# A change to a kernel

A Trainium2 kernel in raw Bass. Each change is traced through the code before it is run; then its result is given, and at the end why.

## The inputs

From the reference program:

~~~python
D_MODEL = 1024
BATCH = 1
SEQ = 512
DEPTH = 1
HEAD_DIM = 64
N_HEADS = 8
N_KV_HEADS = 2
GROUP = N_HEADS // N_KV_HEADS
WINDOW = 128
BLOCK = 128
ATTN_SCALE = HEAD_DIM ** -0.5
ATTN_WIDTH = N_HEADS * HEAD_DIM
KV_WIDTH = N_KV_HEADS * HEAD_DIM
CONV_GROUPS = 8
CONV_WIDTH = CONV_GROUPS * 64
CONV_K = 3
IN_WIDTH = ATTN_WIDTH + 2 * KV_WIDTH + 3 * CONV_WIDTH + 2 * D_MODEL
D_FF = 2816
FFN_CONV_K = 3
NORM_EPS = 1e-5
DEPTH_2 = 2
CHUNK = 64
MIX_WIDTH = D_MODEL
ATT_HEADS = 8
ATT_HEAD_DIM = 64
ATT_WIDTH = ATT_HEADS * ATT_HEAD_DIM
LEFT_CHUNKS = 8
BAND = (LEFT_CHUNKS + 1) * CHUNK
REL_CLIP = 256
RET_HEADS = 4
RET_HEAD_DIM = 128
RET_WIDTH = RET_HEADS * RET_HEAD_DIM
SPLIT_WIDTHS = (ATT_WIDTH, ATT_WIDTH, ATT_WIDTH, ATT_WIDTH,
                RET_WIDTH, RET_WIDTH, RET_WIDTH, RET_WIDTH)
IN_WIDTH_2 = sum(SPLIT_WIDTHS)
EPS = 1e-6
ROPE_BASE = 10000.0
NEG_INF = -1e30
_drawn_inputs = setup_inputs
def setup_inputs(seed=0):
    out = dict(first_inputs(seed))
    for name, value in second_inputs(seed + 1).items():
        if name != "x":
            out[name + "_2"] = value
    return out
def setup_inputs(seed=0):
    import zlib
    import numpy as np
    out = dict(_drawn_inputs(seed))
    spreads = {}
    factors = {'sinks': 7.599, 'ffn_norm': 2.922, 'rel_bias_2': 8.0, 'final_gain_2': 2.867}
    for name, (base, spread) in spreads.items():
        noise = np.random.default_rng([zlib.crc32(name.encode()), seed]).standard_normal(out[name].shape)
        drawn = base * np.exp(spread * noise) if base else spread * noise
        out[name] = __import__('jax').numpy.asarray(drawn.astype(out[name].dtype))
    for name, factor in factors.items():
        out[name] = (out[name] * factor).astype(out[name].dtype)
    return out
~~~

## The kernel

This version passes the check below. Parts that the changes do not touch are left out, as marked.

~~~python
from contextlib import ExitStack
import numpy as np
import concourse.bass as bass
from concourse import mybir
F32 = mybir.dt.float32
F32R = mybir.dt.float32r
I32 = mybir.dt.int32
ALU = mybir.AluOpType
ACT = mybir.ActivationFunctionType
P = 128
SEQ = 512
NB = SEQ // P
D = 1024
KT = D // P
D_FF = 2816
FT = D_FF // P
BAND = 639
MASKED = -1e30
NO_MAX = -3e38
EPS1, EPS2 = 1e-5, 1e-6
RET_HEADS, RET_DIM = 4, 128
FF_PASSES = FT // 2
IN1, BRANCH, OUT1, UP, DOWN = 0, 34, 42, 50, 94
IN2, OUT2, LAYER_UNITS = 116, 148, 40
UNITS = IN2 + 2 * LAYER_UNITS
LAYERS = 2
IN1_TILES = [0, 1, 2, 3, 4, 5, 6, 7, 10, 11, 14, 15, 8, 9, 12, 13, 16, 17] + list(range(18, 34))
IN2_PANELS = [256 * i for i in list(range(6)) + list(range(8, 14)) + [6, 7, 14, 15]]
DOWN_ORDER = [0, 2, 1, 3, 4, 6, 5, 7]
ATT2 = 22
SPREAD_SLOTS = (9, 13, 17)
ATT1 = 20
C_MIX, C_BIN, C_FFN, C_FIN, C_GAIN, C_FGAIN, C_CONV = 0, 8, 42, 50, 58, 74, 82
N_COLS = 94
def emptied(u):
    return u + 1 if u < DOWN else u - IN2 + DOWN + 8 + 1
def shape_constants():
    c = np.arange(SEQ)[None, :]
    p = np.arange(P)[:, None]
    table = np.zeros((P, RET_HEADS * SEQ + 2), np.float32)
    for h in range(RET_HEADS):
        log_g = np.log1p(-(2.0 ** (-5.0 - h)))
        decay = np.exp(np.abs(c - p) * log_g) * RET_DIM ** -0.5
        decay[(p >= 64) & (c < 64)] = 0.0
        table[:, h * SEQ:(h + 1) * SEQ] = decay
    inv = 1.0 / (np.float32(10000.0) ** np.linspace(0.0, 1.0, 64, dtype=np.float32))
    table[:, RET_HEADS * SEQ] = np.concatenate([inv, inv]).astype(np.float32)
    table[:, RET_HEADS * SEQ + 1] = np.where(np.arange(P) < 64, -1.0, 1.0)
    return table
def two_pi_parts(scale):
    rest, parts = 2 * np.pi * scale, []
    for _ in range(5):
        unit = 2.0 ** (np.floor(np.log2(rest)) - 8)
        part = np.floor(rest / unit) * unit
        parts.append(float(part))
        rest -= part
    return parts
# ... lines 58 to 61 left out
):
    constants = nc.inline_tensor(shape_constants(), name="shape_constants")
    constants = constants if isinstance(constants, bass.AP) else constants.ap()
    band_rows = nc.dram_tensor("band_rows", (16, BAND + 1), F32, kind="Internal").ap()
    base = (nc.sbuf_base + 63) // 64 * 64
    K = 1024
    placed = [base]
    def keep(name, shape, dt):
        size = int(np.prod(shape[1:])) * 4
        t = nc.alloc_sbuf_tensor_at(name, shape, dt, offset=placed[0])
        placed[0] += (size + 31) // 32 * 32
        return t
    ident = keep("ident", [P, P], F32)
# ... lines 75 to 84 left out
    factor = keep("factor", [P, SEQ], F32)
# ... lines 86 to 105 left out
    def at(name, shape, dt, kb):
        size = int(np.prod(shape[1:])) * 4
        end = region + int(kb * K) + size
        assert end <= 229344, (name, end - 229344)
        return nc.alloc_sbuf_tensor_at(name, shape, dt, offset=region + int(kb * K))
# ... lines 111 to 153 left out
    straight = at("straight", [P, SEQ], F32, 76)
    swapped = at("swapped", [P, SEQ], F32, 78)
    gate2 = at("gate2", [P, 4, SEQ], F32, 80)
    decayed = at("decayed", [P, 2, SEQ], F32, 88)
    y_hi = at("y_hi", [P, KT, SEQ], F32R, 8)
    y_lo = at("y_lo", [P, KT, SEQ], F32R, 52)
    angle = at("angle", [P, SEQ], F32, 88)
    gained = at("gained", [P, 2, SEQ], F32, 88)
    turns_i = nc.alloc_sbuf_tensor_at("turns_i", [P, SEQ], I32, offset=squares_at)
    turns_f = nc.alloc_sbuf_tensor_at("turns_f", [P, SEQ], F32, offset=squares_at + 4 * SEQ)
    out_rows = at("out_rows", [P, NB, D], F32, 28)
    scaled = at("scaled", [P, 2, SEQ], F32, 44)
    main = [nc.alloc_psum_tensor(f"main{i}", [P, SEQ], F32) for i in range(4)]
    aux = [nc.alloc_psum_tensor(f"aux{i}", [P, SEQ], F32) for i in range(4)]
    def soft1(i, half, n):
        return (soft1_pair[:, i % 3, half, 0:n] if i % 3 < 2 else squares[:, 0, half * 256:half * 256 + n])
    def soft2(i, half, n):
        return soft2_pair[:, i % 3, half, 0:n] if i % 3 < 2 else squares[:, half, 0:n]
    def sem(name):
        return nc.alloc_semaphore(name)
    x_loaded = [sem(f"x_loaded{i}") for i in range(4)]
    mix_loaded = sem("mix_loaded")
    vec_loaded = sem("vec_loaded")
    raw_loaded = [sem("raw_loaded0"), sem("raw_loaded1")]
    bias_loaded = sem("bias_loaded")
    band_stored = sem("band_stored")
    rel_loaded = sem("rel_loaded")
    const_loaded = sem("const_loaded")
    out_stored = sem("out_stored")
    hi_ready = sem("hi_ready")
    lo_ready = sem("lo_ready")
    unit_done = sem("unit_done")
    bank_empty = sem("bank_empty")
    ident_ready = sem("ident_ready")
    vec_turned = sem("vec_turned")
    cols_ready = sem("cols_ready")
    x_turned = sem("x_turned")
# ... lines 191 to 215 left out
    probs_ready = sem("probs_ready")
    probs_turned = sem("probs_turned")
    turned_ready = sem("turned_ready")
    mixed = sem("mixed")
    mixed_read = sem("mixed_read")
# ... lines 221 to 260 left out
        def __init__(self, engine, semaphore):
            self.engine, self.semaphore, self.n = engine, semaphore, 0
            self.counts = {}
        def then(self, instruction):
            self.n += 1
            instruction.then_inc(self.semaphore, 1)
        def settle(self):
            self.engine.wait_ge(self.semaphore, self.counts.get(self.n, self.n))
        def enter_pass(self, passes_before, per_pass):
            self.first = self.n
            self.counts = {self.n + j: self.engine.snap(passes_before * per_pass + (self.n + j))
                           for j in range(1, per_pass + 1)}
        def leave_loop(self, passes):
            self.n, self.counts = self.first + passes * (self.n - self.first), {}
    def snapped(engine, values):
        return [v if isinstance(v, int) else engine.snap(v) for v in values]
    def pass_taps(j, i):
        return taps[:].rearrange("p (j g i c) -> p j g i c", j=3, g=2, c=2)[:, j, :, bass.ds(i, 1), :]\
            .rearrange("p j g i c -> p j g (i c)")
    def tile_rows(w, k0, kn, c0, cn):
        return w[k0 * P:(k0 + kn) * P, c0:c0 + cn].rearrange("(k p) c -> p k c", p=P)
    def first_slot(u):
        return 2 * (u - ATT1)
    def att_step(i):
        return i // NB, i % NB
# ... lines 286 to 288 left out
    def _(sp):
        def panel(n, first, second):
            if n >= 2:
                sp.wait_ge(lo_ready, 2 * n - 2)
            load(n % 2, first, second)
        def load(slot, first, second):
            sp.dma_start(raw[:, slot, 0:4, :], first).then_inc(raw_loaded[slot], 16)
            sp.dma_start(raw[:, slot, 4:8, :], second).then_inc(raw_loaded[slot], 16)
        def projection(n, w, c0):
            panel(n, tile_rows(w, 0, 4, c0, 256), tile_rows(w, 4, 4, c0, 256))
        def x_chunk(c):
            sp.dma_start(x_rows[:, :, 256 * c:256 * c + 256],
                         x[0, :, 256 * c:256 * c + 256].rearrange("(b p) d -> p b d", p=P))\
                .then_inc(x_loaded[c], 16)
# ... lines 303 to 360 left out
        for b in range(NB):
            sp.wait_ge(out_ready, b + 1)
            sp.dma_start(out[0, b * P:(b + 1) * P, :], out_rows[:, b, :]).then_inc(out_stored, 16)
        sp.wait_ge(out_stored, 16 * NB)
    @block.tensor
    def _(pe):
        def products(u, bank, rows, right_hi, right_lo, first, last, waits=None):
            for j, r in enumerate(rows):
                if waits:
                    waits(j)
                hi, lo = w_hi[:, u % 4, r, :], w_lo[:, u % 4, r, :]
                pe.matmul(bank, hi, right_hi[j], start=first and j == 0, stop=False)
                pe.matmul(bank, hi, right_lo[j], start=False, stop=False)
                done = pe.matmul(bank, lo, right_hi[j], start=False, stop=last and j == len(rows) - 1)
            return done
        def operands_wait(u):
            pe.wait_ge(lo_ready, u + 1)
            if u >= 4:
                pe.wait_ge(bank_empty, emptied(u - 4))
        def project(u, phase, order=tuple(range(KT)), middle=None, hi=x_hi, lo=x_lo, ready=x_ready,
                    wait=False):
            operands_wait(u)
            bank = main[u % 4][:]
            def tile_wait(j):
                if wait:
                    pe.wait_ge(ready, KT * phase + j + 1)
            for part in range(2):
                some = order[4 * part:4 * part + 4]
                done = products(u, bank, some, [hi[:, k, :] for k in some], [lo[:, k, :] for k in some],
                                part == 0, part == 1, lambda j, part=part: tile_wait(4 * part + j))
                if part == 0 and middle:
                    middle()
            done.then_inc(unit_done, 1)
        def sum_tokens(column, *squared):
            for b in range(NB):
                for j, tile in enumerate(squared):
                    done = pe.matmul(aux[3][:, column + b:column + b + 1], tile[:, b * P:(b + 1) * P],
                                     mean[:, 0:1], start=j == 0, stop=j == len(squared) - 1)
            return done
        def sum_norm(count, norms=1):
            pe.wait_ge(sq_added, count)
            if norms == 2:
                pe.wait_ge(final_added, KT)
            for which in range(norms):
                done = sum_tokens(NB * which, sum_sq[:, which, :])
            done.then_inc(norm_summed, 1)
        def spread_diagonal():
            pe.matmul(aux[3][:], ones[:], diag_hi[:].rearrange("p b s -> p (b s)"),
                      start=True, stop=False)
            return pe.matmul(aux[3][:], ones[:], diag_lo[:].rearrange("p b s -> p (b s)"),
                             start=False, stop=True)
        def spread_factor(index):
            pe.wait_ge(diagonal_ready, index + 1)
            if index == 3:
                pe.wait_ge(factor_ready, 3)
            spread_diagonal().then_inc(factor_spread, 1)
        def turn_v(source, index, bank):
            for b in range(NB):
                done = pe.transpose(bank[:, b * P:(b + 1) * P], source[:, b * P:(b + 1) * P], ident[:])
            done.then_inc(v_turned, 1)
        def mix(i, step, blocks, value, turned):
            pe.wait_ge(turned_ready, 2 * i + 2)
            if i >= 1:
                pe.wait_ge(mixed_read, i)
            for j, kb in enumerate(blocks):
                for half in range(2):
                    rows = slice(64 * half, 64 * half + 64)
                    done = pe.matmul(aux[3][rows, 0:P], value(kb, half),
                                     turned[:, half, j * P:(j + 1) * P],
                                     start=j == 0, stop=j == len(blocks) - 1)
            done.then_inc(mixed, 1)
        def turn(i, half, n, soft):
            pe.wait_ge(probs_ready, 2 * i + half + 1)
            if 2 * i + half >= 1:
                pe.wait_ge(turned_ready, 2 * i + half)
            for j in range(n):
                done = pe.transpose(aux[2][:, j * P:(j + 1) * P],
                                    soft(i, half, n * P)[:, j * P:(j + 1) * P], ident[:])
            done.then_inc(probs_turned, 1)
        def score(i, query, key, n):
            for half in range(2):
                if i >= 1:
                    pe.wait_ge(peaked, 2 * i - 1 + half)
                rows = slice(64 * half, 64 * half + 64)
                pe.matmul(aux[half][:, 0:n * P], query[rows], key[rows], start=True, stop=True)\
                    .then_inc(scored, 1)
        def attention_slot(s, first, blocks, query, key, value, soft, turned):
            if 3 <= s < 19:
                mix(first + s - 3, s - 3, blocks(s - 3), value(s - 3), turned)
            if 2 <= s < 18:
                turn(first + s - 2, 0, len(blocks(s - 2)), soft)
            if s < 16:
                score(first + s, query(s), key(s), len(blocks(s)))
            if 2 <= s < 18:
                turn(first + s - 2, 1, len(blocks(s - 2)), soft)
        pe.wait_ge(ident_ready, 1)
        pe.wait_ge(mix_loaded, 16)
        pe.transpose(aux[3][:, 0:KT], vec_rows[0:KT, :], ident[0:KT, 0:KT]).then_inc(vec_turned, 1)
        def turn_x(k):
            pe.wait_ge(x_loaded[k // 2], 16)
            if k == 3:
                pe.wait_ge(cols_ready, 1)
            if k >= 4:
                pe.wait_ge(h_ready, k - 3)
            for b in range(NB):
                done = pe.transpose(aux[k % 4][:, b * P:(b + 1) * P], x_rows[:, b, k * P:(k + 1) * P],
                                    ident[:])
            done.then_inc(x_turned, 1)
        turn_x(0)
        turn_x(1)
        for k in range(KT):
            if k + 2 < KT:
                turn_x(k + 2)
# ... lines 474 to 492 left out
        def slot1(s):
            attention_slot(s, 0, blocks1, query1, key1, value1, soft1, turned1)
# ... lines 495 to 525 left out
        with pe.Fori(1, FF_PASSES) as i:
            weights = snapped(pe, [4 * i + UP + part + 1 for part in range(4)])
            banks = snapped(pe, [4 * i + UP + part - 3 for part in range(4)])
            for part in range(4):
                u = UP + part
                pe.wait_ge(lo_ready, weights[part])
                pe.wait_ge(bank_empty, banks[part])
                products(u, main[u % 4][:], range(KT), [x_hi[:, k, :] for k in range(KT)],
                         [x_lo[:, k, :] for k in range(KT)], True, True).then_inc(unit_done, 1)
        for u in range(DOWN, IN2):
            panel, c = divmod(u - DOWN, 2)
            pe.wait_ge(lo_ready, u + 1)
            for j in (2 * panel, 2 * panel + 1):
                half, k = j // 11, 2 * (j % 11)
                if half == 1 and k == 0 and c == 0:
                    pe.wait_ge(bank_empty, emptied(DOWN - 1))
                pe.wait_ge(g_ready, k + 2)
                for ch in range(2):
# ... lines 544 to 552 left out
        for layer in range(LAYERS):
            u0 = IN2 + LAYER_UNITS * layer
            def slot2(s, layer=layer):
                attention_slot(s, 16 + 16 * layer, blocks2, query2, key2, value2, soft2, turned2)
            def ret_mix(r, layer=layer):
                n = 16 * layer + r
                head, j = divmod(r, NB)
                pe.wait_ge(ret_decayed, n + 1)
                if j == 0:
                    if n:
                        pe.wait_ge(ret_read, 4 * layer + head)
                    pe.wait_ge(v_ready, 1 + 8 * layer + 4 + head + 1)
                pe.matmul(aux[2][:, j * P:SEQ], rv[:, j, head * P:(head + 1) * P],
                          decayed[:, r % 2, 0:SEQ - j * P], start=j == 0, stop=j == NB - 1,
                          skip_group_check=True).then_inc(ret_mixed, 1)
# ... lines 568 to 588 left out
            for i in range(32):
                u = u0 + i
                def slot(s, i=i, layer=layer):
                    if s % 2 == 0 and 9 <= s // 2 <= 12 or s % 2 == 0 and 21 <= s // 2 <= 24:
                        t = s // 2 - 9 if s // 2 <= 12 else s // 2 - 21 + 4
                        pe.wait_ge(bank_empty, emptied(u0 + s // 2 - 1))
                        if t == 4:
                            pe.wait_ge(mixed_read, 16 * (layer + 2))
# ... lines 597 to 608 left out
                def middle(i=i, layer=layer):
                    slot(2 * i)
                    if i == 1 and layer == 1:
                        sum_norm(4 * KT)
                    if i == 2 and layer == 1:
                        spread_factor(4)
                    if i == 3 and layer == 0:
                        spread_factor(3)
# ... lines 617 to 623 left out
                def spread_last(layer=layer):
                    pe.wait_ge(ret_diagonal, 4 * layer + RET_HEADS)
                    spread_diagonal().then_inc(ret_spread, 1)
# ... lines 627 to 646 left out
    def _(act):
# ... lines 648 to 650 left out
        def preload(function):
            act.activation(unused[:], ident[:, 0:1], function)
        act.wait_ge(ident_ready, 1)
        preload(ACT.Copy)
        def split(u, loaded=None, done=None):
            if u >= UNITS:
                return
            n = u // 2
            act.wait_ge(raw_loaded[n % 2], 32 * (n // 2 + 1) if loaded is None else loaded)
            if u >= 4:
                act.wait_ge(unit_done, u - 3 if done is None else done)
            act.activation(w_hi[:, u % 4, :, :], raw[:, n % 2, :, (u % 2) * P:(u % 2 + 1) * P],
                           ACT.Copy).then_inc(hi_ready, 1)
        def input_tile(n, k, gain):
            act.activation(x_hi[:, k, :], h[:, k, :], ACT.Copy, scale=gain).then_inc(x_hi_ready, 1)
            square(n, k)
        def square(n, k, two=False):
            last_use = n if n % KT == 0 else n - 1
            if last_use >= 1:
                act.wait_ge(sq_added, last_use)
            if two:
                if n > 2 * KT + 1:
                    act.wait_ge(final_added, n - 2 * KT - 1)
                act.activation(gained[:, n % 2, :], h[:, k, :], ACT.Square,
                               scale=cols[:, C_FIN + k:C_FIN + k + 1])
            act.activation(squares[:, n % 2, :], h[:, k, :], ACT.Square)\
                .then_inc(sq_ready, 1)
        def norm_root(index, norms):
            act.wait_ge(norm_inverted, index + 1)
            act.activation(r_tok[:, 0:norms, :], r_tok[:, 0:norms, :], ACT.Sqrt).then_inc(root_ready, 1)
        def spread(index, target):
            act.wait_ge(factor_spread, index + 1)
            act.activation(target[:], aux[3][:], ACT.Copy).then_inc(factor_ready, 1)
        def exps(i, n, soft, sink=None):
            for half in range(2):
                act.wait_ge(peak_ready, 2 * i + half + 1)
                negative = neg_peak[:, i % 2, half:half + 1]
                if sink is not None:
                    head = sink + half
                    act.activation(sink_exp[:, i % 2, half:half + 1], sink_cols[:, head:head + 1],
                                   ACT.Exp, bias=negative)
                block = soft(i, half, n * P)
                act.activation(block, block, ACT.Exp, bias=negative,
                               accum_out=total[:, i % 2, half:half + 1]).then_inc(exp_ready, 1)
        def copy_turned(i, half, n, turned):
            act.wait_ge(probs_turned, 2 * i + half + 1)
            if i >= 1:
                act.wait_ge(mixed, i)
            act.activation(turned[:, half, 0:n * P], aux[2][:, 0:n * P], ACT.Copy)\
                .then_inc(turned_ready, 1)
        def attention_slot(s, first, blocks, soft, turned, sink):
            if 2 <= s < 18:
                copy_turned(first + s - 2, 0, blocks(s - 2), turned)
            if s < 16:
                exps(first + s, blocks(s), soft, sink(s))
            if 2 <= s < 18:
                copy_turned(first + s - 2, 1, blocks(s - 2), turned)
        act.wait_ge(cols_ready, 1)
        for k in range(KT):
            act.wait_ge(h_ready, k + 1)
            act.activation(x_hi[:, k, :], h[:, k, :], ACT.Copy, scale=cols[:, C_MIX + k:C_MIX + k + 1])\
                .then_inc(x_hi_ready, 1)
            if k == 0:
                split(0)
                split(1)
            square(k, k)
            if k in (4, 6):
                split(k // 2)
        act.wait_ge(cols_ready, 2)
        split(4)
        norm_root(0, 1)
        spread(0, factor)
        blocks1 = lambda s: min(s % NB + 1, 2)
        def slot1(s):
            attention_slot(s, 0, blocks1, soft1, turned1, lambda s: 2 * (s // NB))
        def attn_round(t):
            act.wait_ge(mixed_read, 4 * t + 4)
            act.activation(attn_hi[:, t, :], q1[:, t, :], ACT.Copy).then_inc(attn_hi_ready, 1)
        for u in range(IN1, BRANCH):
            tile = IN1_TILES[u]
# ... lines 731 to 737 left out
            if u < 6:
                act.wait_ge(bank_empty, u + 1)
                row = q1[:, u, :] if u < 4 else k_raw[:] if u == 4 else v_raw[:]
                if u == 4:
# ... lines 742 to 750 left out
            if u == 7:
                act.wait_ge(v_turned, 1)
                turned_v = aux[3][:].rearrange("p (b g d) -> p b g d", b=NB, g=2)
                act.activation(v_rows[:], turned_v, ACT.Copy).then_inc(v_ready, 1)
            if u in (10, 11, 16, 17):
                act.wait_ge(bank_empty, u + 1)
                act.activation(cx[:, u % 2, :], cx[:, u % 2, :], ACT.Identity, bias=bias)\
                    .then_inc(biased, 1)
            if u in (11, 12, 17, 18):
                t = (11, 12, 17, 18).index(u)
                act.wait_ge(conv_made, t + 1)
                act.activation(conv_hi[:, t, :], conv_f[:], ACT.Copy).then_inc(conv_hi_ready, 1)
            if u - ATT1 in (3, 5, 7, 9):
                attn_round((u - ATT1 - 3) // 2)
        def open_gates(m):
            act.wait_ge(bank_empty, 18 + 8 + m + 1)
            for g in range(2):
                tile = 8 * g + m
                done = act.activation(gates[:, tile, :], gates[:, tile, :], ACT.Sigmoid,
                                      bias=cols[:, C_BIN + 18 + tile:C_BIN + 19 + tile])
            done.then_inc(gate_ready, 1)
        open_gates(0)
        for u in range(BRANCH, OUT1):
# ... lines 774 to 778 left out
            act.wait_ge(merge_made, m + 1)
            act.activation(merged_hi[:, m, :], gates[:, m, :], ACT.Copy).then_inc(merged_hi_ready, 1)
        for u in range(OUT1, UP):
            m = u - OUT1
            act.wait_ge(unit_done, u + 1)
            split(u + 4)
            act.wait_ge(bank_empty, u + 1)
            input_tile(KT + m, m, cols[:, C_FFN + m:C_FFN + m + 1])
        norm_root(1, 1)
        def finish_gate(part, count):
            target = gate_y[:, part, :]
            act.wait_ge(up_made, count)
            act.activation(target, target, ACT.Silu).then_inc(silu_ready, 1)
        def finish_value(part, k, count):
            act.wait_ge(g_made, count)
            act.activation(g_hi[:, bass.ds(k, 1), :].rearrange("p k s -> p (k s)"), val_y[:, part, :],
                           ACT.Copy).then_inc(g_hi_ready, 1)
        def feed_forward(i, first):
            units = snapped(act, [4 * i + UP + j for j in range(5)])
            panels = snapped(act, [32 * i + 32 * ((UP + 4 + 2 * j) // 4 + 1) for j in range(2)])
# ... lines 799 to 804 left out
            for part in range(4):
# ... lines 806 to 808 left out
                if first and part == 0:
                    spread(1, factor)
                act.wait_ge(bank_empty, units[part + 1])
                if not first:
                    act.wait_ge(g_made if part < 2 else g_ready, (before, now)[part % 2])
# ... lines 814 to 833 left out
        for u in range(DOWN, IN2):
# ... lines 835 to 842 left out
            if panel in (5, 10):
                n0 = (0 if panel == 5 else 4) + 2 * c
                for n in (n0, n0 + 1):
                    k = DOWN_ORDER[n]
                    act.wait_ge(bank_empty, DOWN + n + 1)
                    act.activation(x_hi[:, k, :], h[:, k, :], ACT.Copy, scale=gg[:, k:k + 1])\
                        .then_inc(x_hi_ready, 1)
# ... lines 850 to 854 left out
        for layer in range(LAYERS):
            u0 = IN2 + LAYER_UNITS * layer
            def slot2(s, layer=layer):
                attention_slot(s, 16 + 16 * layer, blocks2, soft2, turned2, lambda s: None)
            def ret_norm(head, layer=layer):
                act.wait_ge(ret_read, 4 * layer + head + 1)
                act.activation(squares[:, head % 2, :], rq[:, head, :], ACT.Square)\
                    .then_inc(ret_squared, 1)
            def ret_root(head, layer=layer):
                act.wait_ge(ret_inverted, 4 * layer + head + 1)
                act.activation(r_tok[:, 0, :], r_tok[:, 0, :], ACT.Sqrt).then_inc(ret_root_ready, 1)
            def slot(s, layer=layer):
                if ATT2 <= s < ATT2 + 19:
                    slot2(s - ATT2)
                r = s - 43
                if 4 <= r <= 16 and r % 4 == 0:
                    ret_norm(r // 4 - 1)
                if r >= 7 and (r - 7) % 4 == 0:
                    ret_root((r - 7) // 4)
# ... lines 874 to 881 left out
            for i in range(32):
# ... lines 883 to 890 left out
                if 13 <= i < 21:
                    act.wait_ge(bank_empty, emptied(u - 1))
                    if layer or i > 13:
                        act.wait_ge(rotated, 8 * layer + i - 13)
# ... lines 895 to 908 left out
                if i >= 24:
                    n = 8 * layer + i - 24
                    act.wait_ge(bank_empty, emptied(u))
                    act.activation(gate2[:, u % 4, :], gate2[:, u % 4, :], ACT.Silu)\
                        .then_inc(silu_ready, 1)
# ... lines 914 to 918 left out
            act.wait_ge(y_made, 8 * layer + 8)
            act.activation(y_hi[:, 7, :], gate2[:, (u0 + 31) % 4, :], ACT.Copy).then_inc(y_hi_ready, 1)
            split(u0 + 35)
            if layer == LAYERS - 1:
                preload(ACT.Sqrt)
            for i in range(8):
                u = u0 + 32 + i
                act.wait_ge(unit_done, u + 1)
                split(u + 4)
                act.wait_ge(bank_empty, emptied(u))
                n = (3 + layer) * KT + i
                if layer < LAYERS - 1:
# ... lines 931 to 939 left out
        act.activation(out_rows[:, :, (KT - 1) * P:], aux[1][:].rearrange("p (b d) -> p b d", b=NB),
                       ACT.Copy).then_inc(out_copied, 1)
        norm_root(4, 1)
    @block.vector
    def _(dve):
        steps = Steps(dve, vector_step)
        def split(u, rounded=None, done=None):
            if u >= UNITS:
                return
            n = u // 2
            dve.wait_ge(hi_ready, u + 1 if rounded is None else rounded)
            if u >= 4:
                dve.wait_ge(unit_done, u - 3 if done is None else done)
            dve.tensor_tensor(w_lo[:, u % 4, :, :], raw[:, n % 2, :, (u % 2) * P:(u % 2 + 1) * P],
                              w_hi[:, u % 4, :, :].bitcast(F32), ALU.subtract).then_inc(lo_ready, 1)
        def input_rest(n, k, gain):
            dve.wait_ge(x_hi_ready, n + 1)
            dve.scalar_tensor_tensor(x_lo[:, k, :], h[:, k, :], gain, x_hi[:, k, :].bitcast(F32),
                                     ALU.mult, ALU.subtract).then_inc(x_ready, 1)
        def invert_norm(index, eps, two=False):
            dve.wait_ge(norm_summed, index + 1)
            steps.then(dve.tensor_scalar(r_tok[:, 0, :], aux[3][:, 0:NB], eps, None, ALU.add))
            steps.settle()
            if two:
                steps.then(dve.scalar_tensor_tensor(r_tok[:, 1, :], r_tok[:, 0, :], EPS2,
                                                    aux[3][:, NB:2 * NB], ALU.mult, ALU.add))
                steps.settle()
            norms = slice(0, 2 if two else 1)
            dve.reciprocal(r_tok[:, norms, :], r_tok[:, norms, :]).then_inc(norm_inverted, 1)
        def make_diagonal(which, ready=diagonal_ready):
            for b in range(NB):
                steps.then(dve.tensor_scalar(diag_hi[:, b, :], ident[:], r_tok[:, which, b:b + 1], None,
                                             ALU.mult))
            steps.settle()
            for b in range(NB):
                done = dve.scalar_tensor_tensor(diag_lo[:, b, :], ident[:], r_tok[:, which, b:b + 1],
                                                diag_hi[:, b, :].bitcast(F32), ALU.mult, ALU.subtract)
            done.then_inc(ready, 1)
        def apply_factor(u, target, scale=None):
            if scale is None:
                dve.tensor_tensor(target, main[u % 4][:], factor[:], ALU.mult).then_inc(bank_empty, 1)
            else:
                dve.scalar_tensor_tensor(target, main[u % 4][:], scale, factor[:], ALU.mult, ALU.mult)\
                    .then_inc(bank_empty, 1)
        def soften(i, n, table, scale, start, soft):
            for half in range(2):
                dve.wait_ge(scored, 2 * i + half + 1)
                if i >= 3:
                    dve.wait_ge(probs_turned, 2 * (i - 3) + half + 1)
                dve.tensor_tensor_reduce(
                    soft(i, half, n * P), aux[half][:, 0:n * P], table(half), scale,
                    start(half), ALU.add, ALU.max, peak[:, i % 2, half:half + 1]).then_inc(peaked, 1)
            for half in range(2):
                dve.wait_ge(peaked, 2 * i + half + 1)
                dve.tensor_scalar(neg_peak[:, i % 2, half:half + 1], peak[:, i % 2, half:half + 1],
                                  -1.0, None, ALU.mult).then_inc(peak_ready, 1)
        def read_mixed(i, t, b, target):
            dve.wait_ge(mixed, i + 1)
            dve.tensor_copy(target[:, t, b * P:(b + 1) * P], aux[3][:, 0:P]).then_inc(mixed_read, 1)
        def normalise(i, n, soft, with_sink):
            for half in range(2):
                dve.wait_ge(exp_ready, 2 * i + half + 1)
# ... lines 1002 to 1007 left out
            for half in range(2):
                block = soft(i, half, n * P)
                dve.tensor_scalar(block, block, share[:, i % 2, half:half + 1], None, ALU.mult)\
                    .then_inc(probs_ready, 1)
        dve.wait_ge(vec_turned, 1)
        dve.tensor_copy(cols[:, C_MIX:C_MIX + KT], aux[3][:, 0:KT]).then_inc(cols_ready, 1)
# ... lines 1014 to 1043 left out
        def slot1(s):
            if s < 16:
                n = min(s % NB + 1, 2)
                table = window[:, 256 - n * P:256]
                soften(s, n, lambda half: table, 0.125,
                       lambda half: sink_cols[:, 2 * (s // NB) + half:2 * (s // NB) + half + 1], soft1)
            if 1 <= s < 17:
                normalise(s - 1, min((s - 1) % NB + 1, 2), soft1, True)
            if 3 <= s < 19:
                read_mixed(s - 3, (s - 3) // NB, (s - 3) % NB, q1)
        def attn_rest(t):
            dve.wait_ge(attn_hi_ready, t + 1)
            dve.tensor_tensor(attn_lo[:, t, :], q1[:, t, :], attn_hi[:, t, :].bitcast(F32),
                              ALU.subtract).then_inc(attn_ready, 1)
# ... lines 1058 to 1082 left out
        for u in range(IN1, BRANCH):
# ... lines 1084 to 1093 left out
            if u in (11, 12, 17, 18):
                t = (11, 12, 17, 18).index(u)
                dve.wait_ge(bank_empty, u)
                convolve(t, t % 2)
            if u - ATT1 in (3, 5, 7, 9):
                attn_rest((u - ATT1 - 3) // 2)
        def merged_rest(m):
            dve.wait_ge(merge_made, m + 1)
            dve.wait_ge(merged_hi_ready, m + 1)
            dve.tensor_tensor(merged_lo[:, m, :], gates[:, m, :], merged_hi[:, m, :].bitcast(F32),
                              ALU.subtract).then_inc(merged_ready, 1)
        for u in range(BRANCH, OUT1):
# ... lines 1106 to 1109 left out
            dve.tensor_tensor(gates[:, 8 + m, :], aux[u % 4][:], gates[:, 8 + m, :], ALU.mult)\
                .then_inc(bank_empty, 1)
            steps.settle()
            dve.wait_ge(bank_empty, u + 1)
            dve.tensor_tensor(gates[:, m, :], gates[:, m, :], gates[:, 8 + m, :], ALU.add)\
                .then_inc(merge_made, 1)
# ... lines 1116 to 1118 left out
        merged_rest(KT - 1)
        def add_residual(u, k, bank):
            dve.tensor_tensor(h[:, k, :], bank, h[:, k, :], ALU.add).then_inc(bank_empty, 1)
        for u in range(OUT1, UP):
            m = u - OUT1
# ... lines 1124 to 1126 left out
            if m >= 1:
                input_rest(KT + m - 1, m - 1, cols[:, C_FFN + m - 1:C_FFN + m])
        dve.wait_ge(bank_empty, UP)
        input_rest(2 * KT - 1, KT - 1, cols[:, C_FFN + KT - 1:C_FFN + KT])
        invert_norm(1, EPS1)
        dve.wait_ge(root_ready, 2)
        make_diagonal(0)
        def convolve_ff(part, bank, tile, pair):
            target = (gate_y if part < 2 else val_y)[:, part % 2, :]
            tap = lambda j: early_taps[:, j, part // 2, part % 2:part % 2 + 1]
            dve.wait_ge(bank_empty, bank)
            dve.wait_ge(conv_started, tile)
            steps.then(dve.scalar_tensor_tensor(target, up_in[:, part % 2, 1:SEQ + 1], tap(1), target,
# ... lines 1140 to 1143 left out
            if part >= 2:
                dve.wait_ge(up_made, tile)
                dve.wait_ge(silu_ready, pair)
                dve.tensor_tensor(target, target, gate_y[:, part % 2, :], ALU.mult).then_inc(g_made, 1)
        def gated_rest(part, k, count):
            dve.wait_ge(g_made, count)
            dve.wait_ge(g_hi_ready, count)
            tile = [t[:, bass.ds(k, 1), :].rearrange("p k s -> p (k s)") for t in (g_lo, g_hi)]
            dve.tensor_tensor(tile[0], val_y[:, part % 2, :], tile[1].bitcast(F32), ALU.subtract)\
                .then_inc(g_ready, 1)
        def feed_forward(i, first):
            units = snapped(dve, [4 * i + UP + j for j in range(9)])
            tiles = snapped(dve, [4 * i + j for j in range(-1, 4)])
# ... lines 1157 to 1187 left out
        def take_turns(coarse):
            steps.settle()
            steps.then(dve.tensor_scalar(turns_f[:], angle[:], 1.0 / (2 * np.pi * coarse), None, ALU.mult))
            steps.settle()
            steps.then(dve.tensor_copy(turns_i[:], turns_f[:]))
            steps.settle()
            steps.then(dve.tensor_copy(turns_f[:], turns_i[:]))
            for part in two_pi_parts(coarse):
                steps.settle()
                steps.then(dve.scalar_tensor_tensor(angle[:], turns_f[:], -part, angle[:],
                                                    ALU.mult, ALU.add))
# ... lines 1199 to 1220 left out
        def add_gained(n0):
            for n in (n0, n0 + 1):
                dve.wait_ge(sq_ready, 2 * KT + n + 1)
                if n:
                    dve.wait_ge(final_added, n)
                    dve.tensor_tensor(sum_sq[:, 1, :], sum_sq[:, 1, :], gained[:, n % 2, :], ALU.add)\
                        .then_inc(final_added, 1)
                else:
                    dve.tensor_copy(sum_sq[:, 1, :], gained[:, 0, :]).then_inc(final_added, 1)
        for u in range(DOWN, IN2):
# ... lines 1231 to 1236 left out
            if panel in (5, 10):
# ... lines 1238 to 1240 left out
                for ch in range(2):
                    n = (0 if panel == 5 else 4) + 2 * c + ch
                    k = DOWN_ORDER[n]
                    dve.wait_ge(bank_empty, DOWN + n + 1)
                    input_rest(2 * KT + n, k, gg[:, k:k + 1])
            if u in (DOWN + 11, DOWN + 12):
# ... lines 1247 to 1253 left out
        for layer in range(LAYERS):
            u0 = IN2 + LAYER_UNITS * layer
            def slot2(s, layer=layer):
                i = 16 + 16 * layer + s
                t, b = divmod(s, NB)
                if s < 16:
                    soften(i, b + 1, lambda half: rel[:, 2 * t + half, (b + 1) * P - 1::-1], 1.0,
                           lambda half: NO_MAX, soft2)
                if 1 <= s < 17:
                    normalise(i - 1, (s - 1) % NB + 1, soft2, False)
                if 3 <= s < 19:
                    read_mixed(i - 3, (s - 3) // NB, (s - 3) % NB, q2)
            def norm_head(head, layer=layer):
                dve.wait_ge(ret_spread, 4 * layer + head + 1)
                dve.tensor_tensor(rq[:, head, :], aux[3][:], rq[:, head, :], ALU.mult)\
                    .then_inc(ret_normed, 1)
# ... lines 1270 to 1295 left out
            def slot(s):
                if ATT2 <= s < ATT2 + 19:
                    if s == ATT2:
                        dve.wait_ge(masked, layer + 1)
                    slot2(s - ATT2)
                if s >= 43:
                    if s == 43 and layer == 0:
                        dve.wait_ge(decay_loaded, 16)
                    ret_slot(s - 43)
            def rotate_straight(n):
                dve.wait_ge(swap_ready, n + 1)
                dve.tensor_tensor(straight[:], straight[:], cos_t[:], ALU.mult)\
                    .then_inc(straight_ready, 1)
            def gate_tile(t, u, layer=layer):
                dve.wait_ge(silu_ready, 2 * 11 + 8 * layer + t + 1)
                source = q2[:, t, :] if t < 4 else rq[:, t - 4, :]
                if t >= 4:
                    dve.wait_ge(ret_normed, 4 * layer + t - 3)
                dve.tensor_tensor(gate2[:, u % 4, :], gate2[:, u % 4, :], source, ALU.mult)\
                    .then_inc(y_made, 1)
            def gate_rest(t, u, layer=layer):
                dve.wait_ge(y_hi_ready, 8 * layer + t + 1)
                dve.tensor_tensor(y_lo[:, t, :], gate2[:, u % 4, :], y_hi[:, t, :].bitcast(F32),
                                  ALU.subtract).then_inc(y_ready, 1)
# ... lines 1320 to 1373 left out
            for i in range(8):
# ... lines 1375 to 1381 left out
                else:
                    dve.wait_ge(bank_empty, emptied(u))
                    if i >= 2:
                        dve.wait_ge(out_turned, i - 1)
                    dve.tensor_scalar(scaled[:, i % 2, :], h[:, i, :], cols[:, C_FGAIN + i:C_FGAIN + i + 1],
                                      None, ALU.mult).then_inc(scaled_ready, 1)
            if layer < LAYERS - 1:
                dve.wait_ge(bank_empty, emptied(u0 + 39))
                input_rest(3 * KT + 7, 7, cols[:, C_GAIN + KT + 7:C_GAIN + KT + 8])
        invert_norm(4, EPS2)
# ... lines 1392 to 1397 left out
    def _(pool):
# ... lines 1399 to 1413 left out
        def gather(n0, norms_read, tiles=KT):
            for k in range(tiles):
                tile = squares[:, k % 2, :]
                pool.wait_ge(sq_ready, n0 + k + 1)
                if k == 0:
                    if norms_read:
                        pool.wait_ge(norm_summed, norms_read)
                    pool.tensor_copy(sum_sq[:, 0, :], tile).then_inc(sq_added, 1)
                else:
                    pool.wait_ge(sq_added, n0 + k)
                    pool.tensor_tensor(sum_sq[:, 0, :], sum_sq[:, 0, :], tile, ALU.add)\
                        .then_inc(sq_added, 1)
# ... lines 1426 to 1431 left out
        for layer in range(LAYERS):
            pool.wait_ge(rel_loaded, 16 * (layer + 1))
            pool.memset(rel[0:64, :, 0:64], MASKED).then_inc(masked, 1)
            for n in range(8 * layer, 8 * layer + 8):
# ... lines 1436 to 1441 left out
                target = (rq if n % 8 < 4 else rk)[:, n % 4, :]
                pool.tensor_tensor(target, straight[:], swapped[:], ALU.add).then_inc(rotated, 1)
            gather((3 + layer) * KT, 3 + layer, tiles=KT if layer < LAYERS - 1 else KT - 1)
    block_cm.__exit__(None, None, None)
_INS = ["x", "mix_norm", "w_in", "b_in", "sinks", "conv_w", "w_attn_branch", "w_conv_branch", "w_out",
        "ffn_norm", "w_up", "ffn_conv_w", "w_down", "final_norm", "positions_2", "norm_gain_2",
        "w_in_2", "w_out_2", "rel_bias_2", "final_gain_2"]
_OUT = ((1, 512, 1024), "float32")
def kernel(**inputs):
# ... lines 1451 to 1456 left out
    for name in _INS:
        a = _np.ascontiguousarray(inputs[name])
        arrays[f"in_{name}_dram"] = a
        args.append(nc.dram_tensor(f"in_{name}_dram", a.shape, _mybir.dt.from_np(a.dtype),
                                   kind="ExternalInput").ap())
    shape, dtype = _OUT
    args.append(nc.dram_tensor("out_dram", shape, _mybir.dt.from_np(_np.dtype(dtype)),
# ... lines 1464 to 1468 left out
~~~

## The check

Each version is built for the chip and then run in the instruction-level simulator with its race detector on. The run must end, and the outputs must be finite and agree with the reference within bounds. A version can fail by a data race, a semaphore race, a deadlock, NaN or inf, wrong values, a read of memory that it has not written, or a refusal by the build. The simulator fills memory that was never written with NaN and refuses most reads of bytes that still belong to an earlier tile.

## Change 1, to the kernel above

~~~diff
--- before.py
+++ after.py
@@ -32,6 +32,14 @@
 ATT1 = 20
 C_MIX, C_BIN, C_FFN, C_FIN, C_GAIN, C_FGAIN, C_CONV = 0, 8, 42, 50, 58, 74, 82
 N_COLS = 94
+THREE_FIRST, THREE_UNITS = 8, 15
+def main_bank(u):
+    layer_unit = (u - IN2) % LAYER_UNITS
+    if u >= IN2 and THREE_FIRST <= layer_unit < THREE_FIRST + THREE_UNITS:
+        return (layer_unit - THREE_FIRST) % 3
+    return u % 4
+def last_use(u):
+    return next(v for v in range(u - 1, -1, -1) if main_bank(v) == main_bank(u))
 def emptied(u):
     return u + 1 if u < DOWN else u - IN2 + DOWN + 8 + 1
 def shape_constants():
@@ -169,6 +177,10 @@
         return (soft1_pair[:, i % 3, half, 0:n] if i % 3 < 2 else squares[:, 0, half * 256:half * 256 + n])
     def soft2(i, half, n):
         return soft2_pair[:, i % 3, half, 0:n] if i % 3 < 2 else squares[:, half, 0:n]
+    def turned_block(n, half, j):
+        if n <= 2:
+            return aux[2][:, (2 * half + j) * P:(2 * half + j + 1) * P]
+        return (main[3] if half else aux[2])[:, j * P:(j + 1) * P]
     def sem(name):
         return nc.alloc_semaphore(name)
     x_loaded = [sem(f"x_loaded{i}") for i in range(4)]
@@ -376,11 +388,11 @@
         def operands_wait(u):
             pe.wait_ge(lo_ready, u + 1)
             if u >= 4:
-                pe.wait_ge(bank_empty, emptied(u - 4))
+                pe.wait_ge(bank_empty, emptied(last_use(u)))
         def project(u, phase, order=tuple(range(KT)), middle=None, hi=x_hi, lo=x_lo, ready=x_ready,
                     wait=False):
             operands_wait(u)
-            bank = main[u % 4][:]
+            bank = main[main_bank(u)][:]
             def tile_wait(j):
                 if wait:
                     pe.wait_ge(ready, KT * phase + j + 1)
@@ -419,7 +431,7 @@
                 done = pe.transpose(bank[:, b * P:(b + 1) * P], source[:, b * P:(b + 1) * P], ident[:])
             done.then_inc(v_turned, 1)
         def mix(i, step, blocks, value, turned):
-            pe.wait_ge(turned_ready, 2 * i + 2)
+            pe.wait_ge(turned_ready, i + 1)
             if i >= 1:
                 pe.wait_ge(mixed_read, i)
             for j, kb in enumerate(blocks):
@@ -429,14 +441,15 @@
                                      turned[:, half, j * P:(j + 1) * P],
                                      start=j == 0, stop=j == len(blocks) - 1)
             done.then_inc(mixed, 1)
-        def turn(i, half, n, soft):
-            pe.wait_ge(probs_ready, 2 * i + half + 1)
-            if 2 * i + half >= 1:
-                pe.wait_ge(turned_ready, 2 * i + half)
-            for j in range(n):
-                done = pe.transpose(aux[2][:, j * P:(j + 1) * P],
-                                    soft(i, half, n * P)[:, j * P:(j + 1) * P], ident[:])
-            done.then_inc(probs_turned, 1)
+        def turn(i, n, soft):
+            if i >= 1:
+                pe.wait_ge(turned_ready, i)
+            for half in range(2):
+                pe.wait_ge(probs_ready, 2 * i + half + 1)
+                for j in range(n):
+                    done = pe.transpose(turned_block(n, half, j),
+                                        soft(i, half, n * P)[:, j * P:(j + 1) * P], ident[:])
+                done.then_inc(probs_turned, 1)
         def score(i, query, key, n):
             for half in range(2):
                 if i >= 1:
@@ -445,14 +458,12 @@
                 pe.matmul(aux[half][:, 0:n * P], query[rows], key[rows], start=True, stop=True)\
                     .then_inc(scored, 1)
         def attention_slot(s, first, blocks, query, key, value, soft, turned):
+            if s < 16:
+                score(first + s, query(s), key(s), len(blocks(s)))
             if 3 <= s < 19:
                 mix(first + s - 3, s - 3, blocks(s - 3), value(s - 3), turned)
             if 2 <= s < 18:
-                turn(first + s - 2, 0, len(blocks(s - 2)), soft)
-            if s < 16:
-                score(first + s, query(s), key(s), len(blocks(s)))
-            if 2 <= s < 18:
-                turn(first + s - 2, 1, len(blocks(s - 2)), soft)
+                turn(first + s - 2, len(blocks(s - 2)), soft)
         pe.wait_ge(ident_ready, 1)
         pe.wait_ge(mix_loaded, 16)
         pe.transpose(aux[3][:, 0:KT], vec_rows[0:KT, :], ident[0:KT, 0:KT]).then_inc(vec_turned, 1)
@@ -692,19 +703,24 @@
                 block = soft(i, half, n * P)
                 act.activation(block, block, ACT.Exp, bias=negative,
                                accum_out=total[:, i % 2, half:half + 1]).then_inc(exp_ready, 1)
-        def copy_turned(i, half, n, turned):
-            act.wait_ge(probs_turned, 2 * i + half + 1)
+        def copy_turned(i, n, turned):
             if i >= 1:
                 act.wait_ge(mixed, i)
-            act.activation(turned[:, half, 0:n * P], aux[2][:, 0:n * P], ACT.Copy)\
-                .then_inc(turned_ready, 1)
+            if n <= 2:
+                act.wait_ge(probs_turned, 2 * i + 2)
+                both = aux[2][:].rearrange("p (h s) -> p h s", h=2)
+                done = act.activation(turned[:, :, 0:n * P], both[:, :, 0:n * P], ACT.Copy)
+            else:
+                act.wait_ge(probs_turned, 2 * i + 1)
+                act.activation(turned[:, 0, 0:n * P], aux[2][:, 0:n * P], ACT.Copy)
+                act.wait_ge(probs_turned, 2 * i + 2)
+                done = act.activation(turned[:, 1, 0:n * P], main[3][:, 0:n * P], ACT.Copy)
+            done.then_inc(turned_ready, 1)
         def attention_slot(s, first, blocks, soft, turned, sink):
-            if 2 <= s < 18:
-                copy_turned(first + s - 2, 0, blocks(s - 2), turned)
             if s < 16:
                 exps(first + s, blocks(s), soft, sink(s))
             if 2 <= s < 18:
-                copy_turned(first + s - 2, 1, blocks(s - 2), turned)
+                copy_turned(first + s - 2, blocks(s - 2), turned)
         act.wait_ge(cols_ready, 1)
         for k in range(KT):
             act.wait_ge(h_ready, k + 1)
@@ -977,9 +993,9 @@
             done.then_inc(ready, 1)
         def apply_factor(u, target, scale=None):
             if scale is None:
-                dve.tensor_tensor(target, main[u % 4][:], factor[:], ALU.mult).then_inc(bank_empty, 1)
+                dve.tensor_tensor(target, main[main_bank(u)][:], factor[:], ALU.mult).then_inc(bank_empty, 1)
             else:
-                dve.scalar_tensor_tensor(target, main[u % 4][:], scale, factor[:], ALU.mult, ALU.mult)\
+                dve.scalar_tensor_tensor(target, main[main_bank(u)][:], scale, factor[:], ALU.mult, ALU.mult)\
                     .then_inc(bank_empty, 1)
         def soften(i, n, table, scale, start, soft):
             for half in range(2):
~~~

### Trace

1. The diff, in order.
 - Module level: `main_bank(u)` gives layer units 8 to 22 after `IN2` the banks `(lu - 8) % 3`. `last_use(u)` finds the previous unit on the same bank.
 - `turned_block`: for n<=2 both halves lie in `aux[2]`, for n>=3 half 1 lies in `main[3]`.
 - `operands_wait` and `project` use these functions.
 - `mix` waits `turned_ready` i+1, and `turn` handles both halves and waits `turned_ready` i.
 - PE `attention_slot` runs score, mix, turn.
 - ACT `copy_turned` covers both halves with one increment, and the ACT slot runs exps, then copy.
 - `apply_factor` reads `main[main_bank(u)]`.

2. Names. `square` on ACT assigns a local `last_use`. Does it shadow the function that PE calls? That assignment is local to `square`, and `operands_wait` sees the module function. `last_use` is called only for u>=4, where a match exists (u=4 gives 0).

3. Bank map. `IN2` is 116 and `LAYER_UNITS` is 40, both multiples of 4, so outside the window the bank is lu%4.
 - lu 7 uses bank 3. lu 8, 9, 10, 11 use banks 0, 1, 2, 0, and lu 20, 21, 22 use 0, 1, 2.
 - lu 23 uses bank 3, and lu 24, 25, 26 use 0, 1, 2.
 - Last uses: lu 8 gives 4, lu 11 gives 8, lu 22 gives 19, lu 23 gives 7, lu 24 gives 20, lu 26 gives 22, lu 27 gives 23.
 Each project waits for exactly the reader of that earlier unit. For u below 124 the result is u-4, as before; u=116 still waits `emptied(112)` = 99.

4. Do the readers follow the map? `apply_factor` is changed. The feed-forward loop uses `main[u % 4]` with u<`DOWN`, where the map agrees. ACT's wait on `emptied(u - 1)` for 13 <= i < 21 comes after that bank has been evacuated. What it then reads is left out, as are the remaining rotary lines, so no guess is made there.

5. `main[3]` in layer attention. `slot(2 * i)` runs in the middle of unit i, so local slots 0 to 18 are slots 22 to 40, units 11 to 20. The first n=3 step is local step 2, turned in local slot 4, slot 26, unit 13. By then project(13) has waited `emptied` of lu 10, a higher count than lu 7's. The last earlier matmul data in `main[3]` has therefore been read.

6. The other end: may unit 23 overwrite `main[3]` while ACT still reads it? The last turn is local step 15 in slot 39. The mix of that step in slot 40 (unit 20) waits `turned_ready` i+1, which is incremented on the activation that reads `main[3]`. PE passes that before project(23). Closed by `pe.wait_ge(turned_ready, i + 1)`.

7. Does sharing break an open accumulation? Project in units 12 to 19 is halfway through its group when the middle slot runs. Its bank is 0, 1 or 2, and the transposes go to `aux[2]` and `main[3]`. The `first_mm` clearing of bits, by the Trainium skill's "PSUM — Partial Sum Buffer", is confined to one bank, so the partial sum survives.

8. Bank collision between ACT and PE inside a step. With n<=2 both halves share `aux[2]`. ACT waits `probs_turned` 2i+2, so PE has completed both halves. With n>=3 ACT reads `aux[2]` after 2i+1 while PE writes `main[3]`, a different bank. The next turn waits `turned_ready` i+1, after both reads.

9. One increment for two activations: could the first copy be unfinished? The increment is on the later one, and the Trainium skill's "PSUM — Partial Sum Buffer" calls the ScalarE queue strict FIFO. Both are engine instructions, not a trailing nop. The second also waits for the later `probs_turned` value. `open_gates` relies on the same order over two tiles.

10. Shapes. For n=2, half 1 goes to columns 256 to 511. The view `"p (h s) -> p h s", h=2` gives s=256, and `both[:, :, 0:256]` matches `turned[:, :, 0:256]`. For n=1, columns 0:128 and 256:384 are written and exactly those are read. For n=4, 512 columns fit one bank. The activation reads PSUM and writes SBUF, which is legal.

11. Semaphore counts. `turned_ready` is now one per step: i=0 skips the turn's wait, mix(0) waits 1, mix(15) waits 16. In the first layer i=16: turn waits 16, copy waits `mixed` 16, mix waits 17. At i=47 mix waits 48. `probs_turned` still gets two per step, so `soften`'s 2(i-3)+half+1 holds. No printed wait on `turned_ready` keeps the old scale; the omitted part of `slot` cannot be judged.

12. Overwrite of `turned`: copy(i) waits `mixed` i, so mix(i-1) has read it. The read of `aux[3]` by DVE is still guarded by `mixed_read` i.

13. Does the new order deadlock? In slot s:
 - PE score(s) needs peaked of s-1.
 - PE mix(s-3) needs copy(s-3) from ACT slot s-1 and read_mixed(s-4) from DVE slot s-1.
 - PE turn(s-2) needs probabilities from DVE slot s-1 and copy(s-3).
 - DVE soften(s) needs score(s), issued first, and turn(s-3) from PE slot s-1; normalise(s-1) needs exps(s-1).
 - ACT exps(s) needs soften(s); copy(s-2) needs turn(s-2) and mix(s-3).
 Every edge goes to an earlier slot or an earlier item of the same slot. At s=16 to 18 score and exps drop out and only earlier items remain.

14. Score moved ahead of mix and turn: `aux[0]` and `aux[1]` are guarded by its own `peaked` wait, and for s<2 nothing precedes it anyway. `attn_round(0)` waits `mixed_read` 4, given by read_mixed(3) in slot 6 after mix(3), which needs copy(3) from ACT slot 5. That is no later than before.

15. Three-bank pressure: project(lu 14) waits for emptying of lu 11. DVE reaches it after slots no later than those of about unit 11 to 12, which PE has issued before unit 14. The exact DVE order is left out, yet two units of slack remain. `split` still waits on `unit_done` u-3 for the four weight slots, untouched.

16. After attention, `ret_mix` on `aux[2]` starts from slot 44, past the mix in slot 40 that saw all copies. The soft buffer of i=47 lies in `squares`. `ret_norm` writes it only from slot 47, after `ret_read`, which follows PE work issued after the last transpose.

17. Weighing: no printed line yields a fault. The riskiest access is the half-1 transpose into `main[3]`. It is closed at entry by `pe.wait_ge(bank_empty, emptied(last_use(u)))` and at exit by `pe.wait_ge(turned_ready, i + 1)`. The remaining risk is an omitted line that still names `main[u % 4]` in layer units 8 to 22. The forecast is a pass.

Verdict before the run: it passes the check (chance of passing: 84 in 100).

### Result

The version passed the check. It also gave the right result on a Trainium2 chip.

## Why change 1 passed

A near version failed with a data race:

~~~text
PsumBankConflict: PSUM bank conflict (core 0): DVE READ(aux3) and the earlier PE WRITE(aux3) both use PSUM bank 7, partitions 0-31, and nothing orders them: the earlier instruction is PE instruction #3360 and engine DVE is only synchronized with PE instructions through #3354.
Prior Instruction I-3351 :  PE Matmult out=[dt.float32@aux3_set+384:[[512, 128], [1, 128]]] in=[dt.float32@ident_49_set:[[128, 128], [1, 128]], dt.float32@soft2_pair_117_set+768:[[2048, 128], [1, 128]]] start_tensor_calc=True stop_tensor_calc=True is_transpose=True tile_size=(128, 128) tile_position=(0, 0)  update:S[probs_turned]++1
[cut]
~~~

From that version to this one:

~~~diff
--- before.py
+++ after.py
@@ -33,4 +33,12 @@
 C_MIX, C_BIN, C_FFN, C_FIN, C_GAIN, C_FGAIN, C_CONV = 0, 8, 42, 50, 58, 74, 82
 N_COLS = 94
+THREE_FIRST, THREE_UNITS = 8, 15
+def main_bank(u):
+    layer_unit = (u - IN2) % LAYER_UNITS
+    if u >= IN2 and THREE_FIRST <= layer_unit < THREE_FIRST + THREE_UNITS:
+        return (layer_unit - THREE_FIRST) % 3
+    return u % 4
+def last_use(u):
+    return next(v for v in range(u - 1, -1, -1) if main_bank(v) == main_bank(u))
 def emptied(u):
     return u + 1 if u < DOWN else u - IN2 + DOWN + 8 + 1
@@ -173,7 +181,5 @@
         if n <= 2:
             return aux[2][:, (2 * half + j) * P:(2 * half + j + 1) * P]
-        if half == 0:
-            return aux[2][:, j * P:(j + 1) * P]
-        return aux[3][:, (j + 1) * P:(j + 2) * P] if j < 3 else aux[1][:, 3 * P:4 * P]
+        return (main[3] if half else aux[2])[:, j * P:(j + 1) * P]
     def sem(name):
         return nc.alloc_semaphore(name)
@@ -383,9 +389,9 @@
             pe.wait_ge(lo_ready, u + 1)
             if u >= 4:
-                pe.wait_ge(bank_empty, emptied(u - 4))
+                pe.wait_ge(bank_empty, emptied(last_use(u)))
         def project(u, phase, order=tuple(range(KT)), middle=None, hi=x_hi, lo=x_lo, ready=x_ready,
                     wait=False):
             operands_wait(u)
-            bank = main[u % 4][:]
+            bank = main[main_bank(u)][:]
             def tile_wait(j):
                 if wait:
@@ -709,7 +715,5 @@
                 act.activation(turned[:, 0, 0:n * P], aux[2][:, 0:n * P], ACT.Copy)
                 act.wait_ge(probs_turned, 2 * i + 2)
-                done = act.activation(turned[:, 1, 0:3 * P], aux[3][:, P:4 * P], ACT.Copy)
-                if n == 4:
-                    done = act.activation(turned[:, 1, 3 * P:], aux[1][:, 3 * P:], ACT.Copy)
+                done = act.activation(turned[:, 1, 0:n * P], main[3][:, 0:n * P], ACT.Copy)
             done.then_inc(turned_ready, 1)
         def attention_slot(s, first, blocks, soft, turned, sink):
@@ -990,7 +994,7 @@
         def apply_factor(u, target, scale=None):
             if scale is None:
-                dve.tensor_tensor(target, main[u % 4][:], factor[:], ALU.mult).then_inc(bank_empty, 1)
+                dve.tensor_tensor(target, main[main_bank(u)][:], factor[:], ALU.mult).then_inc(bank_empty, 1)
             else:
-                dve.scalar_tensor_tensor(target, main[u % 4][:], scale, factor[:], ALU.mult, ALU.mult)\
+                dve.scalar_tensor_tensor(target, main[main_bank(u)][:], scale, factor[:], ALU.mult, ALU.mult)\
                     .then_inc(bank_empty, 1)
         def soften(i, n, table, scale, start, soft):
~~~

The easiest place to break is the bank that takes half 1 of a three- or four-block turn. In the near version `turned_block` put its first three blocks in `aux[3][:, (j + 1) * P:(j + 2) * P]`, beside the mixed result in columns 0:128, and a fourth in `aux[1][:, 3 * P:4 * P]`. PE issues `mix` and then `turn` in one slot. DVE's `read_mixed` waits only for `mixed`, so its read of `aux[3][:, 0:P]` could meet the following transposes. The message shows this: a DVE read of aux3 against a PE transpose to `aux3_set+384` that increments `probs_turned`. The DVE reader is likely `read_mixed`, since its instruction is not printed. Disjoint columns do not help: the message counts by bank and partitions, and the PSUM page says a different address in the same bank and quadrant still collides.

Now `(main[3] if half else aux[2])` leaves aux[3] to the mix. `main_bank` keeps layer units 8 to 22 on banks 0 to 2, so main[3] rests between layer units 7 and 23. At entry, `emptied(last_use(u))` for layer unit 13 waits on layer unit 10, past unit 7. At exit, `pe.wait_ge(turned_ready, i + 1)` in the last mix follows ACT's final read. `apply_factor` reads through the same map.

The trace in hindsight. The forecast was right. Steps 5 and 6 decided it, with the bank map of step 3: main[3] is free from the first three-block turn, in layer unit 13, until ACT's last copy is seen in unit 20. Step 8 separated the ACT read from the PE write. Step 12 touched aux[3] only through `mixed_read`, without asking what else writes that bank; `turned_block` now names no part of it. The doubts of steps 4 and 11 about left-out readers and `turned_ready` waits are settled for the run made. Step 15's DVE order and step 16's start of `ret_mix` at slot 44 rested on left-out lines or a guess; the pass bears them out for this run only.

To carry over. When transposes or matmuls are moved into a spare part of a PSUM bank, check every other engine's read of that whole bank, not only the columns. If a rotation is shortened to free a bank, follow its last reader before the loan and its first writer after it.
